# A change to a kernel

A Trainium2 kernel in raw Bass. Each change is traced through the code before it is run; then its result is given, and at the end why.

## The inputs

From the reference program:

~~~python
D_MODEL = 1024
BATCH = 1
SEQ = 4096
DEPTH = 1
CHUNK = 64
N_META = 16
WINDOW = 128
WIN_CHUNKS = WINDOW // CHUNK
HEAD_DIM = 64
N_Q_HEADS = 8
N_KV_HEADS = 2
Q_PER_KV = N_Q_HEADS // N_KV_HEADS
ATTN_WIDTH = N_Q_HEADS * HEAD_DIM
KV_WIDTH = N_KV_HEADS * HEAD_DIM
CONV_WIDTH = D_MODEL // 2
CONV_K = 3
N_BRANCH = 2
N_GROUPS = 4
EXPERTS_PER_GROUP = 8
N_EXPERTS = N_GROUPS * EXPERTS_PER_GROUP
TOP_K = 2
EXPERT_HIDDEN = D_MODEL // 2
LN_EPS = 1e-5
NEG_INF = -1e30
IN_WIDTHS = (ATTN_WIDTH, KV_WIDTH, KV_WIDTH, CONV_WIDTH, CONV_WIDTH, CONV_WIDTH, N_BRANCH * D_MODEL)
IN_COLS = sum(IN_WIDTHS)
IN_SPLITS = tuple(int(c) for c in np.cumsum(IN_WIDTHS)[:-1])
kernel_name = "hybrid_swa_sink_shortconv_hiermoe_deepnorm"
_drawn_inputs = setup_inputs
def setup_inputs(seed: int = 0) -> dict:
    key = jax.random.key(seed)
    ks = jax.random.split(key, 24)
    f32 = jnp.float32
    beta = (8.0 * DEPTH) ** -0.25
    nrm = lambda k, shape, s: jax.random.normal(k, shape, f32) * s
    D = D_MODEL
    col_scale = np.ones((IN_COLS,), np.float32)
    v0 = ATTN_WIDTH + KV_WIDTH
    col_scale[v0:v0 + KV_WIDTH] = beta
    w_in = nrm(ks[2], (DEPTH, D, IN_COLS), D ** -0.5) * jnp.asarray(col_scale)
    return {
        "x": nrm(ks[0], (BATCH, SEQ, D), 1.0),
        "meta_tokens": nrm(ks[1], (N_META, D), 1.0),
        "ln0_g": 1.0 + nrm(ks[3], (D,), 0.02),
        "ln0_b": nrm(ks[4], (D,), 0.02),
        "w_in": w_in,
        "attn_sinks": nrm(ks[5], (DEPTH, N_Q_HEADS), 1.0),
        "conv_w": nrm(ks[6], (DEPTH, CONV_K, CONV_WIDTH), CONV_K ** -0.5),
        "w_attn_out": nrm(ks[7], (DEPTH, ATTN_WIDTH, D), beta * ATTN_WIDTH ** -0.5),
        "w_conv_out": nrm(ks[8], (DEPTH, CONV_WIDTH, D), beta * CONV_WIDTH ** -0.5),
        "w_o": nrm(ks[9], (DEPTH, D, D), beta * D ** -0.5),
        "ln1_g": 1.0 + nrm(ks[10], (DEPTH, D), 0.02),
        "ln1_b": nrm(ks[11], (DEPTH, D), 0.02),
        "w_router_group": nrm(ks[12], (DEPTH, D, N_GROUPS), D ** -0.5),
        "b_router_group": nrm(ks[13], (DEPTH, N_GROUPS), 0.01),
        "w_router_expert": nrm(ks[14], (DEPTH, D, N_EXPERTS), D ** -0.5),
        "b_router_expert": nrm(ks[15], (DEPTH, N_EXPERTS), 0.01),
        "w_exp_gate": nrm(ks[16], (DEPTH, N_EXPERTS, D, EXPERT_HIDDEN), D ** -0.5),
        "w_exp_up": nrm(ks[17], (DEPTH, N_EXPERTS, D, EXPERT_HIDDEN), D ** -0.5),
        "w_exp_down": nrm(ks[18], (DEPTH, N_EXPERTS, EXPERT_HIDDEN, D), beta * EXPERT_HIDDEN ** -0.5),
        "ln2_g": 1.0 + nrm(ks[19], (DEPTH, D), 0.02),
        "ln2_b": nrm(ks[20], (DEPTH, D), 0.02),
    }
def setup_inputs(seed=0):
    import zlib
    import numpy as np
    out = dict(_drawn_inputs(seed))
    spreads = {}
    factors = {'meta_tokens': 64.0,
     'attn_sinks': 33.031,
     'b_router_group': 27.268,
     'b_router_expert': 22.361,
     'ln2_g': 8.065,
     'ln2_b': 8.377,
     'w_attn_out': 4.239}
    for name, (base, spread) in spreads.items():
        noise = np.random.default_rng([zlib.crc32(name.encode()), seed]).standard_normal(out[name].shape)
        drawn = base * np.exp(spread * noise) if base else spread * noise
        out[name] = __import__('jax').numpy.asarray(drawn.astype(out[name].dtype))
    for name, factor in factors.items():
        out[name] = (out[name] * factor).astype(out[name].dtype)
    return out
~~~

## The kernel

This version passes the check below. Parts that the changes do not touch are left out, as marked.

~~~python
import concourse.bass as bass
from concourse import mybir
from contextlib import ExitStack
import math
FP32 = mybir.dt.float32
F32R = mybir.dt.float32r
I32 = mybir.dt.int32
ALU = mybir.AluOpType
ACT = mybir.ActivationFunctionType
AX = mybir.AxisListType.X
P = 128
ALPHA = 2.0 ** 0.25
# ... lines 13 to 16 left out
HEADS = 8
PAIRS = HEADS // 2
TAPS = 3
TOK = 512
TILES = TOK // P
BOTH = 1024
NOWHERE = 65536.0
def hold(eng, sem, value):
    eng.wait_ge(sem, value)
    eng.nop(nofuse=True)
def layernorm_stats(v, rows, x, stats, moments, ln_step, step0, ln_moments):
    half = x.shape[1] // 2
# ... lines 29 to 36 left out
def mixer(nc, t, x, w_in, w_attn_out, w_conv_out, w_o, h1, logits):
    D = x.shape[1]
    S = x.shape[0]
    KD = D // P
# ... lines 41 to 45 left out
    META = t["meta"].shape[0]
    PREV = META + CHUNK
    KEYS = PREV + P
    G, E = t["w_rg"].shape[1], t["w_re"].shape[1]
# ... lines 50 to 98 left out
    with ExitStack() as ctx:
        def sb(name, shape, dt=FP32):
            return ctx.enter_context(nc.sbuf_tensor(name, shape, dt))
        def sem(name):
            return ctx.enter_context(nc.semaphore(name))
        raw = sb("raw", [P, RAW, D])
        w_hi = sb("w_hi", [P, 2, D], F32R)
        w_lo = sb("w_lo", [P, 2, D], F32R)
# ... lines 107 to 113 left out
        bias = sb("bias", [P, HEADS, KEYS])
# ... lines 115 to 125 left out
        ident = sb("ident", [P, P])
        g0, b0 = sb("ln0_gain", [P, D]), sb("ln0_bias", [P, D])
        g1, b1 = sb("ln1_gain", [P, D]), sb("ln1_bias", [P, D])
        stats = sb("stats", [P, 2, 6])
        moments = sb("moments", [P, TILES, 2])
        rstd = sb("rstd", [P, TILES, 1])
        minus_half = sb("minus_half", [P, 1])
        top = sb("top", [P, 4])
# ... lines 134 to 164 left out
        banks = [ctx.enter_context(nc.psum_tensor(f"bank{i}", [P, TOK], FP32)) for i in range(8)]
        pj = banks[0:2]
        quad = banks[2:6]
        tp = banks[6:8]
        with ExitStack() as c1, nc.Block() as block:
            def sem1(name):
                return c1.enter_context(nc.semaphore(name))
            meta_in, consts_in, x_in = sem1("meta_in"), sem1("consts_in"), sem1("x_in")
# ... lines 173 to 177 left out
            ident_ready, dist_ready = sem1("ident_ready"), sem1("dist_ready")
# ... lines 179 to 284 left out
            def _(a):
                for what, n in order:
# ... lines 287 to 297 left out
                    if kind == "k":
                        for tt in range(TILES):
                            ins = a.activation(kT[:, tt, 0:META], got, ACT.Copy)
                    elif kind == "v":
                        ins = a.activation(vmT[:, :], got, ACT.Copy)
                    elif kind == "cc":
                        ins = a.activation(work[2][:, 2 * i:2 * i + 2], got[:, META - 2:META], ACT.Copy)
                    else:
                        a.wait_ge(pj_taken, n)
                        for c in range(2):
                            ins = a.activation(u_tail[:, i, c:c + 1], got[:, META - 2 + c:META - 1 + c], ACT.Copy,
                                               scale=work[2][:, 2 * i + c:2 * i + c + 1])
# ... lines 310 to 383 left out
        with nc.Block() as block:
# ... lines 385 to 413 left out
            def _(po):
                def deviation(n, i1):
                    hold(po, ln_moments, n + 1)
                    rsqrt(po, P, moments[:, i1, :], rstd[:, i1, :], minus_half, ln_rstd, 2 * n)
                def scale(n, i1, rows, gain, shift):
# ... lines 419 to 439 left out
            def _(a):
                def split_hi(b, s):
                    uses = raw_uses(s, b) if s < N else raw_uses(0, b + 1)
                    a.wait_ge(raw_in[s % RAW], uses)
                    a.wait_ge(strip_done, b * N + s + 1)
                    a.activation(w_hi[:, s % 2, :], raw[:, s % RAW, :], ACT.Copy).then_inc(hi_ready, 1)
# ... lines 446 to 471 left out
                with a.Fori(0, BLOCKS) as b:
                    for s, (kind, i) in enumerate(strips):
# ... lines 474 to 488 left out
                        if 0 <= n < UNITS:
                            a.wait_ge(s_prep, b * UNITS + n + 1)
                            tt, half = n // 2, n % 2
                            for q in range(4):
                                hh = 4 * half + q
                                head = hh // 2 + 4 * (hh % 2)
                                a.activation(prob[:, n % 2, q, :], prob[:, n % 2, q, :], ACT.Exp,
                                             bias=neg_top[:, n % 2, q:q + 1],
# ... lines 497 to 512 left out
                        if kind == "out":
                            a.wait_ge(m_ready, b * KD + i + 1)
                            a.activation(mT_hi[:, i, :], work[2][:, 0:TOK], ACT.Copy).then_inc(mhi_ready, 1)
# ... lines 516 to 527 left out
            def _(v):
                def measure(n, i1, rows):
                    layernorm_stats(v, P, rows[:, i1, :], stats, moments[:, i1, :], ln_step, n, ln_moments)
                def normalize(n, i1, rows):
                    v.wait_ge(ln_moments, n + 1)
                    v.wait_ge(ln_rstd, 2 * n + 2)
                    v.tensor_scalar(rows[:, i1, :], rows[:, i1, :], moments[:, i1, 0:1], rstd[:, i1, 0:1],
                                    ALU.subtract, ALU.mult).then_inc(ln_normed, 1)
# ... lines 536 to 542 left out
                def take_logits(b, block_of):
                    v.wait_ge(lg_ready, b + 1)
                    v.tensor_tensor(logits[:, bass.ds(block_of * TILES, TILES), :],
                                    quad[1][:, 0:TILES * L].rearrange("p (t l) -> p t l", l=L),
                                    b_r[:, :].unsqueeze(1).to_broadcast([P, TILES, L]), ALU.add).then_inc(lg_taken, 1)
                v.sem_inc(lo_ready, RAW)
                v.sem_inc(strip_done, 2)
                v.sem_inc(pj_taken[0], 1)
                v.sem_inc(pj_taken[1], 1)
                v.sem_inc(wo_taken, 1)
                v.sem_inc(hx_lo, 1)
# ... lines 554 to 556 left out
                with v.Fori(0, BLOCKS) as b:
                    steps = [0]
                    def link(ins):
                        steps[0] += 1
                        ins.then_inc(dve_step, 1)
                        v.wait_ge(dve_step, b * DVE_STEPS + steps[0])
                    def split_lo(s):
                        v.wait_ge(hi_ready, b * N + s + 1)
                        v.tensor_tensor(w_lo[:, s % 2, :], raw[:, s % RAW, :], w_hi[:, s % 2, :].bitcast(FP32),
                                        ALU.subtract).then_inc(lo_ready, 1)
# ... lines 567 to 578 left out
                    for s, (kind, i) in enumerate(strips):
# ... lines 580 to 591 left out
                        if n >= 5 and n % 2 == 1 and (n - 5) // 2 < TILES:
                            tt = (n - 5) // 2
                            v.wait_ge(oThi_ready, b * TILES + tt + 1)
                            v.tensor_tensor(oT_lo[:, :, tt * P:(tt + 1) * P],
                                            quad[3][:, :].rearrange("p (k c) -> p k c", k=KA),
                                            oT_hi[:, :, tt * P:(tt + 1) * P].bitcast(FP32),
                                            ALU.subtract).then_inc(oTlo_ready, 1)
# ... lines 599 to 607 left out
                        if 0 <= n < UNITS:
                            tt, half = n // 2, n % 2
                            v.wait_ge(s_ready, b * UNITS + n + 1)
                            for g in range(2):
                                ins = v.scalar_tensor_tensor(
# ... lines 613 to 632 left out
                        if s > CONV0 and strips[s - 1][0] == "cb":
                            i1 = strips[s - 1][1]
                            v.wait_ge(zhi_ready, b * KC + i1 + 1)
                            v.tensor_tensor(zT_lo[:, i1, :], work[3][:, 0:TOK], zT_hi[:, i1, :].bitcast(FP32),
                                            ALU.subtract).then_inc(zlo_ready, 1)
# ... lines 638 to 655 left out
                        if kind == "cb":
# ... lines 657 to 659 left out
                            v.sem_inc(z_ready, 1)
                        if kind == "out":
# ... lines 662 to 670 left out
                            v.tensor_tensor(mT_lo[:, i, :], work[2][:, 0:TOK], mT_hi[:, i, :].bitcast(FP32),
                                            ALU.subtract).then_inc(mlo_ready, 1)
                        if kind == "wo" and i % 4 == 3:
# ... lines 674 to 676 left out
                            for tt in range(TILES):
# ... lines 678 to 681 left out
                                part = h[:, tt, half * TOK:(half + 1) * TOK]
                                v.scalar_tensor_tensor(out=part, in0=part, scalar=ALPHA, in1=quad[tt][:, :],
                                                       op0=ALU.mult, op1=ALU.add).then_inc(wo_taken, 1)
# ... lines 685 to 690 left out
                        if s in HX_AT:
# ... lines 692 to 695 left out
                            v.tensor_tensor(hT_lo[dst], tp[q % 2][:, :].rearrange("p (k c) -> p k c", k=4),
                                            hT_hi[dst].bitcast(FP32), ALU.subtract).then_inc(hx_lo, 1)
                    assert steps[0] == DVE_STEPS
                v.wait_ge(wo_taken, BLOCKS * 2 * TILES + 1)
                for i1 in range(TILES):
# ... lines 701 to 704 left out
                    v.scalar_tensor_tensor(out=rows, in0=rows, scalar=moments[:, i1, 0:1], in1=g1[:, :],
                                           op0=ALU.subtract, op1=ALU.mult).then_inc(ln_normed, 1)
                    v.wait_ge(ln_normed, n + 1)
                    v.wait_ge(ln_rstd, 2 * n + 2)
                    v.scalar_tensor_tensor(out=rows, in0=rows, scalar=rstd[:, i1, 0:1], in1=b1[:, :],
                                           op0=ALU.mult, op1=ALU.add).then_inc(ln_done, 1)
# ... lines 711 to 716 left out
            def _(pe):
                def product(out, hi, lo, x_hi, x_lo, first, last):
                    pe.matmul(out, hi, x_hi, start=first, stop=False)
                    pe.matmul(out, hi, x_lo, start=False, stop=False)
                    return pe.matmul(out, lo, x_hi, start=False, stop=last)
# ... lines 722 to 744 left out
                with pe.Fori(0, BLOCKS) as b:
                    pe.wait_ge(hx_lo, b * 2 * TILES + 1)
                    for s, (kind, i) in enumerate(strips):
# ... lines 748 to 795 left out
                        else:
# ... lines 797 to 800 left out
                            for part, (x_hi, x_lo, k0, ks) in enumerate(parts):
# ... lines 802 to 807 left out
                                mm.then_inc(strip_done if part == len(parts) - 1 else branch_ready, 1)
# ... lines 809 to 873 left out
def route(nc, t, logits, keep):
    NT = logits.shape[1]
    G, E = t["w_rg"].shape[1], t["w_re"].shape[1]
    EG = E // G
    L = G + E
    row_index, slot_weight, bounds, slot_tiles = keep
    MT = slot_tiles
    SECOND = TOK + NT * P
    with ExitStack() as ctx:
        def sb(name, shape, dt=FP32):
            return ctx.enter_context(nc.sbuf_tensor(name, shape, dt))
        def sem(name):
            return ctx.enter_context(nc.semaphore(name))
        before = sb("r_before", [P, P])
# ... lines 888 to 896 left out
        hot1, hot2, both = sb("r_hot1", [P, NT, E]), sb("r_hot2", [P, NT, E]), sb("r_both", [P, NT, E])
# ... lines 898 to 902 left out
        code, over_part, over_out = sb("r_code", [P, MT]), sb("r_over_part", [P, MT]), sb("r_over_out", [P, MT])
        second = sb("r_second", [P, MT])
        gap, gap_exp = sb("r_gap", [P, NT]), sb("r_gap_exp", [P, NT])
        earlier = sb("r_earlier", [P, NT, E])
        total = sb("r_total", [P, E])
# ... lines 908 to 912 left out
        OH = 8
        hot_lo, hot_hi = sb("r_hot_lo", [P, OH, P]), sb("r_hot_hi", [P, OH, MT])
        listed = sb("r_listed", [P, OH, 2, MT])
        ranks = [ctx.enter_context(nc.psum_tensor(f"r_rank{i}", [P, TOK], FP32)) for i in range(2)]
# ... lines 917 to 923 left out
        def number_tile(eng, j, made):
            if j >= OH:
                eng.wait_ge(hots_used, j - OH + 1)
            eng.tensor_scalar(hot_hi[:, j % OH, :], count_up[:, 0:MT], tile_of[:, j:j + 1], None,
                              ALU.is_equal).then_inc(made, 1)
        with nc.Block() as block:
            @block.gpsimd
            def _(po):
                steps = [0]
                def link(ins):
                    steps[0] += 1
                    ins.then_inc(po_step, 1)
# ... lines 936 to 951 left out
            def _(a):
# ... lines 953 to 957 left out
                for j in range(2 * NT):
# ... lines 959 to 964 left out
                    for q in range(2):
                        ins = a.activation(listed[:, j % OH, q, :], hot_hi[:, j % OH, :], ACT.Copy,
                                           scale=worth[:, j, q:q + 1])
                    ins.then_inc(worth_made, 1)
            @block.vector
            def _(v):
                steps = [0]
                def link(ins):
                    steps[0] += 1
# ... lines 974 to 979 stand in the diff
                def first_best(values, best, n, hot, tied):
                    link(v.tensor_tensor(tie[:, :, 0:n], values, over(best[:, :], n), ALU.is_equal))
                    link(v.tensor_tensor(tie[:, :, 0:n], tie[:, :, 0:n],
                                         desc[:, E - n:E].unsqueeze(1).to_broadcast([P, NT, n]), ALU.mult))
                    link(v.tensor_reduce(tied[:, :], tie[:, :, 0:n], AX, ALU.max))
# ... lines 985 to 987 left out
                v.tensor_tensor(gdiff[:, :, :], g_logits, over(gmax[:, :], G), ALU.subtract).then_inc(diff_ready, 1)
                first_best(g_logits, gmax, G, group, tied0)
                v.wait_ge(exp_ready, 1)
                link(v.tensor_reduce(gsum[:, :], gexp[:, :, :], AX, ALU.add))
# ... lines 992 to 995 left out
                link(v.tensor_reduce(inside[:, :, :], masked[:, :, :].rearrange("p t (g e) -> p t e g", g=G),
                                     AX, ALU.add))
                link(v.tensor_reduce(best1[:, :], inside[:, :, :], AX, ALU.max))
                first_best(inside[:, :, :], best1, EG, place1, tied1)
                link(v.scalar_tensor_tensor(out=inside[:, :, :], in0=place1[:, :, :], scalar=NEG_INF,
                                            in1=inside[:, :, :], op0=ALU.mult, op1=ALU.add))
                link(v.tensor_reduce(best2[:, :], inside[:, :, :], AX, ALU.max))
                v.tensor_tensor(gap[:, :], best2[:, :], best1[:, :], ALU.subtract).then_inc(diff_ready, 1)
                first_best(inside[:, :, :], best2, EG, place2, tied2)
                for hot, place in ((hot1, place1), (hot2, place2)):
                    ins = v.tensor_tensor(by_group(hot[:, :, :]), spread(group[:, :, :]),
                                          place[:, :, :].unsqueeze(2).to_broadcast([P, NT, G, EG]), ALU.mult)
                link(ins)
                v.tensor_tensor(both[:, :, :], hot1[:, :, :], hot2[:, :, :], ALU.add).then_inc(both_ready, 1)
# ... lines 1010 to 1042 left out
                link(v.tensor_scalar(first[:, :], first[:, :], float(P), None, ALU.mult))
                for q in range(2):
                    part = slice(q * half, (q + 1) * half)
                    link(v.tensor_tensor(earlier[:, part, :], earlier[:, part, :],
                                         ranks[q][:, :].rearrange("p (t e) -> p t e", e=E), ALU.add))
                link(v.tensor_tensor(earlier[:, :, :], earlier[:, :, :],
                                     first[:, :].unsqueeze(1).to_broadcast([P, NT, E]), ALU.add))
                for q, hot in enumerate((hot1, hot2)):
                    link(v.tensor_tensor(hot[:, :, :], hot[:, :, :], earlier[:, :, :], ALU.mult))
                    link(v.tensor_reduce(slot_f[:, q, :], hot[:, :, :], AX, ALU.add))
# ... lines 1053 to 1058 left out
                v.wait_ge(places_ready, 2)
                for j in range(2 * NT):
                    if j % 3:
                        number_tile(v, j, hi_made_dve)
                    if j >= OH:
                        v.wait_ge(hots_used, j - OH + 1)
# ... lines 1065 to 1083 stand in the diff
                pe.wait_ge(both_ready, 1)
                flat = both[:, :, :].rearrange("p t e -> p (t e)")
                for q in range(2):
                    pe.matmul(ranks[q][:, :], before[:, :], flat[:, q * TOK:(q + 1) * TOK], start=True, stop=True)
                    mm = pe.matmul(totals[q][:, :], ones[:, :], flat[:, q * TOK:(q + 1) * TOK], start=True, stop=True)
                mm.then_inc(counted, 1)
                for j in range(2 * NT):
                    pe.wait_ge(lo_made, j + 1)
                    pe.wait_ge(worth_made, j + 1)
                    mm = pe.matmul(ranks[0][:, 0:2 * MT], hot_lo[:, j % OH, :],
# ... lines 1094 to 1097 left out
                mm.then_inc(listed_up, 1)
def experts(nc, t, h1, out, keep):
    S, D = out.shape
    E, _, F = t["w_gate"].shape
    KD, KF = D // P, F // P
    row_index, slot_weight, bounds, MT = keep
# ... lines 1104 to 1109 stand in the diff
            w, j = (t["w_gate"], c) if c < GC else (t["w_up"], c - GC)
            return w[bass.ds(e, 1), j * KC * P:(j + 1) * KC * P, :].rearrange("o (k p) n -> p (o k) n", p=P)
        j = c - 2 * GC
        return t["w_down"][bass.ds(e, 1), j * P:(j + 1) * P, :].rearrange("o p n -> p (o n)")
    with ExitStack() as ctx:
        def sb(name, shape, dt=FP32):
            return ctx.enter_context(nc.sbuf_tensor(name, shape, dt))
        def sem(name):
            return ctx.enter_context(nc.semaphore(name))
        raw = sb("e_raw", [P, CH, D])
        w_hi, w_lo = sb("e_w_hi", [P, CH, D], F32R), sb("e_w_lo", [P, CH, D], F32R)
        rows = sb("e_rows", [P, D])
        xT_hi, xT_lo = sb("e_xT_hi", [P, KD, P], F32R), sb("e_xT_lo", [P, KD, P], F32R)
        act = sb("e_act", [P, F])
        prod = sb("e_prod", [P, F])
        aT_hi, aT_lo = sb("e_aT_hi", [P, KF, P], F32R), sb("e_aT_lo", [P, KF, P], F32R)
        base, both, done = sb("e_base", [P, D]), sb("e_both", [P, D]), sb("e_done", [P, D])
# ... lines 1127 to 1164 stand in the diff
                def load(e, c):
                    dst = raw[:, c, :]
                    if c < 2 * GC:
                        dst = dst.rearrange("p (k n) -> p k n", k=KC)
                    sp.dma_start(dst, chunk(e, c)).then_inc(raw_in[c], 16)
                for c in range(CH):
                    if c == GC:
                        sp.wait_ge(rows_in, 16)
                    load(0, c)
                for dst, row in ((gain, t["ln2_g"]), (shift, t["ln2_b"])):
                    sp.dma_start(dst[:, :], row.unsqueeze(0).to_broadcast([P, D])).then_inc(consts_in, 16)
                with sp.Fori(0, E - 1) as e:
                    for c in range(CH):
                        hold(sp, *split_count(e, c, False))
# ... lines 1179 to 1252 stand in the diff
                    for half in range(2):
                        a.wait_ge(t_ready, count + half + 1)
                        a.activation(xT_hi[:, 4 * half:4 * half + 4, :],
                                     tp[half][:, :].rearrange("p (k c) -> p k c", k=4), ACT.Copy).then_inc(t_hi, 1)
# ... lines 1257 to 1295 stand in the diff
                    for half in range(2):
                        v.wait_ge(t_hi, hi_count + half + 1)
                        part = slice(4 * half, 4 * half + 4)
                        v.tensor_tensor(xT_lo[:, part, :], tp[half][:, :].rearrange("p (k c) -> p k c", k=4),
                                        xT_hi[:, part, :].bitcast(FP32), ALU.subtract).then_inc(t_lo, 1)
                def split_lo(e, c):
# ... lines 1302 to 1357 stand in the diff
                    pe.matmul(out_p, hi, x_hi, start=first, stop=False)
                    pe.matmul(out_p, hi, x_lo, start=False, stop=False)
                    return pe.matmul(out_p, lo, x_hi, start=False, stop=last)
                def transposes(rows_count):
                    pe.wait_ge(rows_in, rows_count)
                    for half in range(2):
                        for k in range(4):
# ... lines 1365 to 1370 stand in the diff
                    span = pe.value_load(bounds[0:1, 4, bass.ds(e, 1)], min_val=1, max_val=BOTH * MT - 1)
                    lo, hi = span % BOTH, span // BOTH
# ... lines 1373 to 1380 stand in the diff
                                if k % KC == 0:
                                    pe.wait_ge(*split_count(e, c, False))
# ... lines 1383 to 1410 stand in the diff
    x2, out2 = x[0], out[0]
    S, D = x2.shape
    E = w_router_expert.shape[2]
    NT = S // P
    slot_tiles = 2 * NT + E + 1
    slot_tiles += slot_tiles % 2
    t = dict(meta=meta_tokens, ln0_g=ln0_g, ln0_b=ln0_b, ln1_g=ln1_g[0], ln1_b=ln1_b[0], ln2_g=ln2_g[0],
             ln2_b=ln2_b[0], sinks=attn_sinks[0], conv_w=conv_w[0], w_rg=w_router_group[0],
             b_rg=b_router_group[0], w_re=w_router_expert[0], b_re=b_router_expert[0],
             w_gate=w_exp_gate[0], w_up=w_exp_up[0], w_down=w_exp_down[0])
    h1 = nc.dram_tensor("h1_rows", [2 * (TOK + S), D], FP32).ap()
    with ExitStack() as ctx:
        def sb(name, shape, dt=FP32):
# ... lines 1424 to 1430 stand in the diff
_INS = ["x", "meta_tokens", "ln0_g", "ln0_b", "w_in", "attn_sinks", "conv_w", "w_attn_out", "w_conv_out", "w_o",
        "ln1_g", "ln1_b", "w_router_group", "b_router_group", "w_router_expert", "b_router_expert",
        "w_exp_gate", "w_exp_up", "w_exp_down", "ln2_g", "ln2_b"]
def kernel(**inputs):
    import numpy as _np
    import concourse.bacc as _bacc
# ... lines 1437 to 1449 left out
~~~

## The check

Each version is built for the chip and then run in the instruction-level simulator with its race detector on. The run must end, and the outputs must be finite and agree with the reference within bounds. A version can fail by a data race, a semaphore race, a deadlock, NaN or inf, wrong values, a read of memory that it has not written, or a refusal by the build. The simulator fills memory that was never written with NaN and refuses most reads of bytes that still belong to an earlier tile.

## Change 1, to the kernel above

~~~diff
--- before.py
+++ after.py
@@ -974,6 +974,9 @@
                     ins.then_inc(step, 1)
                     v.wait_ge(step, steps[0])
                 v.memset(ones[:, :], 1.0)
+                v.memset(slot_weight[:, 0:2], 0.0)
+                v.memset(row_index[:, 0:2, 0:2], 0)
+                v.memset(row_index[:, 0:2, 2:4], int(NOWHERE))
                 v.wait_ge(tables, 4)
                 def over(ap, n):
                     return ap.unsqueeze(2).to_broadcast([P, NT, n])
@@ -1065,19 +1068,19 @@
                     v.tensor_scalar(hot_lo[:, j % OH, :], count_up[:, :], in_tile[:, j:j + 1], None, ALU.is_equal)\
                      .then_inc(lo_made, 1)
                 v.wait_ge(listed_up, 1)
-                v.tensor_copy(slot_weight[:, :], ranks[0][:, MT:2 * MT])
+                v.tensor_copy(slot_weight[:, 2:], ranks[0][:, MT:2 * MT])
                 link(v.tensor_copy(code[:, :], ranks[0][:, 0:MT]))
-                v.tensor_copy(row_index[:, :, 1], code[:, :])
+                v.tensor_copy(row_index[:, 2:, 1], code[:, :])
                 v.tensor_scalar(over_out[:, :], code[:, :], float(SECOND), NOWHERE, ALU.is_lt, ALU.mult)
                 v.tensor_scalar(over_part[:, :], code[:, :], float(SECOND), NOWHERE, ALU.is_ge, ALU.mult)
                 link(v.tensor_scalar(second[:, :], code[:, :], float(SECOND), float(SECOND), ALU.is_ge, ALU.mult))
-                v.tensor_tensor(row_index[:, :, 0], code[:, :], second[:, :], ALU.subtract)
-                v.scalar_tensor_tensor(out=row_index[:, :, 3], in0=code[:, :], scalar=-float(SECOND + TOK),
+                v.tensor_tensor(row_index[:, 2:, 0], code[:, :], second[:, :], ALU.subtract)
+                v.scalar_tensor_tensor(out=row_index[:, 2:, 3], in0=code[:, :], scalar=-float(SECOND + TOK),
                                        in1=over_out[:, :], op0=ALU.add, op1=ALU.add)
                 link(v.scalar_tensor_tensor(out=over_part[:, :], in0=code[:, :], scalar=float(SECOND),
                                             in1=over_part[:, :], op0=ALU.add, op1=ALU.add))
                 link(v.tensor_scalar(code[:, :], code[:, :], 1.0, NOWHERE, ALU.is_lt, ALU.mult))
-                v.tensor_tensor(row_index[:, :, 2], over_part[:, :], code[:, :], ALU.add)
+                v.tensor_tensor(row_index[:, 2:, 2], over_part[:, :], code[:, :], ALU.add)
             @block.tensor
             def _(pe):
                 pe.wait_ge(tables, 4)
@@ -1104,6 +1107,7 @@
     least = 2 * S // P
     GC = KD * F // D
     CH = 3 * GC
+    DC = CH - 2 * GC
     KC = KD // GC
     def chunk(e, c):
         if c < 2 * GC:
@@ -1127,38 +1131,36 @@
         finished = sb("e_finished", [P, D])
         gain, shift = sb("e_gain", [P, D]), sb("e_shift", [P, D])
         stats, moments = sb("e_stats", [P, 2, 6]), sb("e_moments", [P, 2])
-        rstd, offset = sb("e_rstd", [P, 1]), sb("e_offset", [P, 1])
+        rstd = sb("e_rstd", [P, 1])
         minus_half = sb("e_minus_half", [P, 1])
         x_at, y_at, out_at = sb("e_x_at", [P, 1], I32), sb("e_y_at", [P, 2], I32), sb("e_out_at", [P, 1], I32)
         ident = sb("e_ident", [P, P])
         bank = [ctx.enter_context(nc.psum_tensor(f"e_bank{i}", [P, TOK], FP32)) for i in range(8)]
-        gate_p, up_p, aT_p, tp, yp = bank[0], bank[1], bank[2:4], bank[4:6], bank[6:8]
+        gate_p, up_p, aT_p, tp, yp = bank[0], bank[1], bank[2], bank[4:6], bank[6:8]
         raw_in = [sem(f"e_raw_in{c}") for c in range(CH)]
         hi_ready, lo_ready = sem("e_hi_ready"), sem("e_lo_ready")
         down_hi, down_lo = sem("e_down_hi"), sem("e_down_lo")
-        gate_ready = sem("e_gate_ready")
-        up_ready = sem("e_up_ready")
-        act_ready = sem("e_act_ready")
-        prod_ready = sem("e_prod_ready")
-        aT_up, aT_himade, a_ready = sem("e_aT_up"), sem("e_aT_himade"), sem("e_a_ready")
+        gate_ready, up_ready = sem("e_gate_ready"), sem("e_up_ready")
+        act_ready, prod_ready = sem("e_act_ready"), sem("e_prod_ready")
+        aT_ready, a_hi, a_ready = sem("e_aT_ready"), sem("e_a_hi"), sem("e_a_ready")
         rows_in, x_at_set = sem("e_rows_in"), sem("e_x_at_set")
         y_at_set, out_at_set = sem("e_y_at_set"), sem("e_out_at_set")
-        t_ready = sem("e_t_ready")
-        t_hi, t_lo = sem("e_t_hi"), sem("e_t_lo")
-        y_ready = sem("e_y_ready")
-        y_taken = sem("e_y_taken")
-        ident_ready = sem("e_ident_ready")
+        t_ready, t_hi, t_lo = sem("e_t_ready"), sem("e_t_hi"), sem("e_t_lo")
+        y_ready, y_taken = sem("e_y_ready"), sem("e_y_taken")
+        ident_ready, zeros_ready = sem("e_ident_ready"), sem("e_zeros_ready")
         consts_in = sem("e_consts_in")
         base_in, part_out, rows_out = sem("e_base_in"), sem("e_part_out"), sem("e_rows_out")
-        stats_made, moments_made, rstd_made, normed, gained = (
-            sem("e_stats_made"), sem("e_moments_made"), sem("e_rstd_made"), sem("e_normed"), sem("e_gained"))
-        def tiles_of(eng, e, values=2):
+        stats_made, moments_made, rstd_made, centred, finish = (
+            sem("e_stats_made"), sem("e_moments_made"), sem("e_rstd_made"), sem("e_centred"), sem("e_finish"))
+        def tiles_of(eng, e):
             return [eng.value_load(bounds[0:1, q, bass.ds(e, 1)], min_val=0, max_val=top)
-                    for q, top in ((0, MT - 1), (1, MT - 1), (2, MT))[0:values]]
+                    for q, top in ((0, MT - 1), (1, MT - 1), (2, MT))]
+        def count_tiles(eng):
+            return eng.value_load(bounds[0:1, 1, E - 1:E], min_val=least, max_val=MT - 2)
         def split_count(e, c, high):
             if c < 2 * GC:
                 return (hi_ready if high else lo_ready), e * 2 * GC + c + 1
-            return (down_hi if high else down_lo), e * (CH - 2 * GC) + c - 2 * GC + 1
+            return (down_hi if high else down_lo), e * DC + c - 2 * GC + 1 + DC
         with nc.Block() as block:
             @block.sync
             def _(sp):
@@ -1179,74 +1181,64 @@
                         load(e + 1, c)
             @block.gpsimd
             def _(po):
-                po.memset(minus_half[:, :], -0.5)
-                po.memset(both[:, :], 0.0).then_inc(rstd_made, 1)
-                po.memset(rstd[:, :], 0.0).then_inc(rstd_made, 1)
-                po.memset(offset[:, :], 0.0).then_inc(rstd_made, 1)
                 po.memset(ident[:, :], 0.0).then_inc(ident_ready, 1)
                 po.wait_ge(ident_ready, 1)
                 po.affine_select(out=ident[:, :], in_=ident[:, :], compare_op=ALU.not_equal, fill=1.0, base=0,
                                  pattern=[[-1, P]], channel_multiplier=1).then_inc(ident_ready, 1)
-                total = po.value_load(bounds[0:1, 1, E - 1:E], min_val=least, max_val=MT - 2)
+                po.memset(minus_half[:, :], -0.5)
+                total = count_tiles(po)
                 def gather_rows(g):
-                    hold(po, t_ready, g * 2 + 2)
-                    po.tensor_copy(x_at[:, :], row_index[:, bass.ds(g, 1), 0]).then_inc(x_at_set, 1)
+                    hold(po, t_ready, g * 2)
+                    po.tensor_copy(x_at[:, :], row_index[:, bass.ds(g + 2, 1), 0]).then_inc(x_at_set, 1)
                     hold(po, x_at_set, g + 1)
                     po.indirect_dma_start(out=rows[:, :], out_offset=None, in_=h1[0:TOK + S, :],
                                           in_offset=bass.IndirectOffsetOnAxis(ap=x_at[:, 0:1], axis=0))\
                       .then_inc(rows_in, 16)
                     hold(po, rows_in, g * 16 + 16)
                 def gather_base(g):
-                    po.tensor_copy(y_at[:, :], row_index[:, bass.ds(g, 1), 1:3].rearrange("p o q -> p (o q)"))\
+                    po.tensor_copy(y_at[:, :], row_index[:, bass.ds(g + 2, 1), 1:3].rearrange("p o q -> p (o q)"))\
                       .then_inc(y_at_set, 1)
-                    hold(po, y_at_set, g + 1)
+                    hold(po, y_at_set, g + 2)
                     po.indirect_dma_start(out=base[:, :], out_offset=None, in_=h1[:, :],
                                           in_offset=bass.IndirectOffsetOnAxis(ap=y_at[:, 0:1], axis=0))\
                       .then_inc(base_in, 16)
                 def store_part(g):
-                    hold(po, y_taken, g * 2 + 4)
+                    hold(po, y_taken, g * 2 + 6)
                     po.indirect_dma_start(out=h1[:, :],
                                           out_offset=bass.IndirectOffsetOnAxis(ap=y_at[:, 1:2], axis=0),
                                           in_=both[:, :], in_offset=None,
                                           bounds_check=h1.shape[0] - 1, oob_is_err=False).then_inc(part_out, 16)
                 def deviation(g):
-                    po.tensor_copy(out_at[:, :], row_index[:, bass.ds(g, 1), 3]).then_inc(out_at_set, 1)
-                    hold(po, moments_made, g + 1)
+                    hold(po, moments_made, g + 2)
                     po.tensor_scalar(rstd[:, :], moments[:, 1:2], LN_EPS / (ALPHA * ALPHA), None, ALU.add)\
                       .then_inc(rstd_made, 1)
-                    hold(po, rstd_made, g * 3 + 4)
+                    hold(po, rstd_made, g * 2 + 5)
                     po.tensor_tensor(rstd[:, :], rstd[:, :], minus_half[:, :], ALU.pow).then_inc(rstd_made, 1)
-                    hold(po, rstd_made, g * 3 + 5)
-                    po.tensor_scalar(offset[:, :], moments[:, 0:1], rstd[:, 0:1], -1.0, ALU.mult, ALU.mult)\
-                      .then_inc(rstd_made, 1)
                 def store_rows(g):
-                    hold(po, normed, g + 2)
-                    po.tensor_tensor(done[:, :], done[:, :], gain[:, :], ALU.mult).then_inc(gained, 1)
-                    hold(po, rows_out, g * 16 + 16)
-                    hold(po, gained, g * 2 + 4)
-                    po.tensor_tensor(finished[:, :], done[:, :], shift[:, :], ALU.add).then_inc(gained, 1)
-                    hold(po, gained, g * 2 + 5)
-                    hold(po, out_at_set, g + 1)
+                    po.tensor_copy(out_at[:, :], row_index[:, bass.ds(g + 2, 1), 3]).then_inc(out_at_set, 1)
+                    hold(po, out_at_set, g + 3)
+                    hold(po, finish, g + 3)
                     po.indirect_dma_start(out=out[:, :],
                                           out_offset=bass.IndirectOffsetOnAxis(ap=out_at[:, 0:1], axis=0),
                                           in_=finished[:, :], in_offset=None,
                                           bounds_check=S - 1, oob_is_err=False).then_inc(rows_out, 16)
                 gather_rows(0)
-                gather_base(0)
+                gather_base(-1)
                 po.indirect_dma_start(out=finished[:, :], out_offset=None, in_=h1[:, :],
                                       in_offset=bass.IndirectOffsetOnAxis(ap=y_at[:, 0:1], axis=0))\
                   .then_inc(rows_out, 16)
                 gather_rows(1)
-                po.wait_ge(consts_in, 32)
                 with po.Fori(0, total) as g:
                     gather_rows(g + 2)
-                    store_part(g)
-                    deviation(g)
+                    store_rows(g - 2)
+                    store_part(g - 1)
+                    deviation(g - 1)
                     hold(po, part_out, g * 16 + 16)
-                    gather_base(g + 1)
-                    store_rows(g)
-                hold(po, base_in, total * 16 + 16)
-                hold(po, rows_out, total * 16 + 16)
+                    gather_base(g)
+                store_rows(total - 2)
+                deviation(total - 1)
+                store_rows(total - 1)
+                hold(po, rows_out, total * 16 + 48)
             @block.scalar
             def _(a):
                 def evacuate(count):
@@ -1257,39 +1249,30 @@
                 def split_hi(e, c):
                     a.wait_ge(raw_in[c], e * 16 + 16)
                     a.activation(w_hi[:, c, :], raw[:, c, :], ACT.Copy).then_inc(split_count(e, c, True)[0], 1)
-                def normalise(rstds, scaled):
-                    a.wait_ge(rstd_made, rstds + 3)
-                    a.wait_ge(gained, scaled + 1)
-                    a.activation(done[:, :], both[:, :], ACT.Identity, bias=offset[:, 0:1], scale=rstd[:, 0:1])\
-                     .then_inc(normed, 1)
-                total = a.value_load(bounds[0:1, 1, E - 1:E], min_val=least, max_val=MT - 2)
+                a.sem_inc(down_hi, DC)
                 for c in range(2 * GC):
                     if c == GC:
-                        evacuate(2)
+                        evacuate(0)
                     split_hi(0, c)
                 with a.Fori(0, E) as e:
-                    lo, hi, swap = tiles_of(a, e, 3)
+                    lo, hi, swap = tiles_of(a, e)
                     with a.Fori(lo, hi) as g:
-                        with a.If(g == lo):
-                            a.wait_ge(y_ready, g * 2 + 2)
-                            for c in range(2 * GC, CH):
-                                split_hi(e, c)
-                        normalise(g * 3, g * 2)
                         a.wait_ge(gate_ready, g + 1)
                         a.activation(act[:, :], gate_p[:, :], ACT.Silu).then_inc(act_ready, 1)
                         with a.If(g == swap):
                             for c in range(GC):
                                 split_hi(e + 1, c)
-                        for j in range(KF):
-                            if j == 2:
-                                evacuate(g * 2 + 4)
-                            a.wait_ge(aT_up, g * KF + j + 1)
-                            a.activation(aT_hi[:, j, :], aT_p[j % 2][:, 0:P], ACT.Copy).then_inc(aT_himade, 1)
+                        evacuate(g * 2 + 2)
                         with a.If(g == swap):
-                            a.wait_ge(up_ready, g + 1)
                             for c in range(GC, 2 * GC):
                                 split_hi(e + 1, c)
-                normalise(total * 3, total * 2)
+                        a.wait_ge(aT_ready, g + 1)
+                        a.activation(aT_hi[:, :, :], aT_p[:, :].rearrange("p (k c) -> p k c", k=KF), ACT.Copy)\
+                         .then_inc(a_hi, 1)
+                        with a.If(g == lo):
+                            a.wait_ge(y_ready, g * 2 + 2)
+                            for c in range(2 * GC, CH):
+                                split_hi(e, c)
             @block.vector
             def _(v):
                 def evacuate(hi_count):
@@ -1302,56 +1285,68 @@
                     v.wait_ge(*split_count(e, c, True))
                     v.tensor_tensor(w_lo[:, c, :], raw[:, c, :], w_hi[:, c, :].bitcast(FP32), ALU.subtract)\
                      .then_inc(split_count(e, c, False)[0], 1)
-                v.sem_inc(act_ready, 1)
-                v.sem_inc(t_ready, 2)
-                v.sem_inc(y_ready, 2)
+                def add_base(g):
+                    v.wait_ge(base_in, g * 16 + 32)
+                    for half in range(2):
+                        v.wait_ge(y_ready, g * 2 + 3 + half)
+                        part = slice(half * TOK, (half + 1) * TOK)
+                        v.scalar_tensor_tensor(out=both[:, part], in0=yp[half][:, :],
+                                               scalar=slot_weight[:, bass.ds(g + 2, 1)], in1=base[:, part],
+                                               op0=ALU.mult, op1=ALU.add).then_inc(y_taken, 1)
+                    for half in range(2):
+                        v.wait_ge(y_taken, g * 2 + 5 + half)
+                        ins = v.bn_stats(stats[:, half, :], both[:, half * TOK:(half + 1) * TOK])
+                    ins.then_inc(stats_made, 1)
+                    hold(v, stats_made, g + 2)
+                    v.bn_aggr(moments[:, :], stats[:, :, :]).then_inc(moments_made, 1)
+                def normalise(g):
+                    v.wait_ge(moments_made, g + 3)
+                    v.scalar_tensor_tensor(out=done[:, :], in0=both[:, :], scalar=moments[:, 0:1], in1=gain[:, :],
+                                           op0=ALU.subtract, op1=ALU.mult).then_inc(centred, 1)
+                    v.wait_ge(centred, g + 3)
+                    v.wait_ge(rstd_made, g * 2 + 6)
+                    v.wait_ge(rows_out, g * 16 + 48)
+                    v.scalar_tensor_tensor(out=finished[:, :], in0=done[:, :], scalar=rstd[:, 0:1],
+                                           in1=shift[:, :], op0=ALU.mult, op1=ALU.add).then_inc(finish, 1)
+                total = count_tiles(v)
+                v.memset(aT_hi[:, :, :].bitcast(FP32), 0.0)
+                v.memset(aT_lo[:, :, :].bitcast(FP32), 0.0).then_inc(a_ready, 1)
+                for c in range(2 * GC, CH):
+                    v.memset(w_hi[:, c, :].bitcast(FP32), 0.0)
+                    v.memset(w_lo[:, c, :].bitcast(FP32), 0.0).then_inc(down_lo, 1)
+                v.memset(both[:, :], 0.0)
+                v.memset(moments[:, :], 0.0).then_inc(moments_made, 1)
+                v.memset(rstd[:, :], 0.0).then_inc(rstd_made, 2)
                 v.sem_inc(y_taken, 2)
-                v.sem_inc(gained, 3)
+                v.wait_ge(consts_in, 32)
                 for c in range(2 * GC):
                     if c == GC:
                         evacuate(0)
                     split_lo(0, c)
                 with v.Fori(0, E) as e:
-                    lo, hi, swap = tiles_of(v, e, 3)
-                    def splits(down, ahead):
-                        if down:
-                            with v.If(g == lo):
-                                for c in down:
-                                    split_lo(e, 2 * GC + c)
+                    lo, hi, swap = tiles_of(v, e)
+                    with v.Fori(lo, hi) as g:
                         with v.If(g == swap):
-                            for c in ahead:
+                            for c in range(GC):
                                 split_lo(e + 1, c)
-                    with v.Fori(lo, hi) as g:
-                        splits((0, 1, 2), (0, 1, 2))
-                        v.wait_ge(act_ready, g + 2)
+                        v.wait_ge(act_ready, g + 1)
                         v.wait_ge(up_ready, g + 1)
-                        for j in range(KF):
-                            part = slice(j * P, (j + 1) * P)
-                            v.tensor_tensor(prod[:, part], up_p[:, part], act[:, part], ALU.mult)\
-                             .then_inc(prod_ready, 1)
-                        for j in range(KF):
-                            if j == 2:
-                                evacuate(g * 2 + 2)
-                            if j == KF - 1:
-                                splits((3,), (3,))
-                            v.wait_ge(aT_himade, g * KF + j + 1)
-                            v.tensor_tensor(aT_lo[:, j, :], aT_p[j % 2][:, 0:P], aT_hi[:, j, :].bitcast(FP32),
-                                            ALU.subtract).then_inc(a_ready, 1)
-                        splits((), range(GC, 2 * GC))
-                        v.wait_ge(base_in, g * 16 + 16)
-                        v.wait_ge(normed, g + 1)
-                        for half in range(2):
-                            v.wait_ge(y_ready, g * 2 + 3 + half)
-                            part = slice(half * TOK, (half + 1) * TOK)
-                            v.scalar_tensor_tensor(out=both[:, part], in0=yp[half][:, :],
-                                                   scalar=slot_weight[:, bass.ds(g, 1)], in1=base[:, part],
-                                                   op0=ALU.mult, op1=ALU.add).then_inc(y_taken, 1)
-                        for half in range(2):
-                            v.wait_ge(y_taken, g * 2 + 3 + half)
-                            ins = v.bn_stats(stats[:, half, :], both[:, half * TOK:(half + 1) * TOK])
-                        ins.then_inc(stats_made, 1)
-                        hold(v, stats_made, g + 1)
-                        v.bn_aggr(moments[:, :], stats[:, :, :]).then_inc(moments_made, 1)
+                        v.tensor_tensor(prod[:, :], up_p[:, :], act[:, :], ALU.mult).then_inc(prod_ready, 1)
+                        evacuate(g * 2 + 2)
+                        normalise(g - 2)
+                        with v.If(g == swap):
+                            for c in range(GC, 2 * GC):
+                                split_lo(e + 1, c)
+                        v.wait_ge(a_hi, g + 1)
+                        v.tensor_tensor(aT_lo[:, :, :], aT_p[:, :].rearrange("p (k c) -> p k c", k=KF),
+                                        aT_hi[:, :, :].bitcast(FP32), ALU.subtract).then_inc(a_ready, 1)
+                        add_base(g - 1)
+                        with v.If(g == lo):
+                            for c in range(2 * GC, CH):
+                                split_lo(e, c)
+                normalise(total - 2)
+                add_base(total - 1)
+                normalise(total - 1)
             @block.tensor
             def _(pe):
                 def product(out_p, hi, lo, x_hi, x_lo, first, last):
@@ -1365,6 +1360,18 @@
                             c = (4 * half + k) * P
                             mm = pe.transpose(tp[half][:, k * P:(k + 1) * P], rows[:, c:c + P], ident[:, :])
                         mm.then_inc(t_ready, 1)
+                def down(g, splits):
+                    pe.wait_ge(a_ready, g + 2)
+                    pe.wait_ge(y_taken, g * 2 + 4)
+                    for j in range(KF):
+                        pe.wait_ge(down_lo, splits + j + 1)
+                        for half in range(2):
+                            w = slice(half * TOK, (half + 1) * TOK)
+                            mm = product(yp[half][:, :], aT_hi[:, j, :], aT_lo[:, j, :],
+                                         w_hi[:, 2 * GC + j, w], w_lo[:, 2 * GC + j, w], j == 0, j == KF - 1)
+                            if j == KF - 1:
+                                mm.then_inc(y_ready, 1)
+                total = count_tiles(pe)
                 pe.wait_ge(ident_ready, 2)
                 transposes(16)
                 with pe.Fori(0, E) as e:
@@ -1373,8 +1380,6 @@
                     with pe.Fori(lo, hi) as g:
                         pe.wait_ge(t_lo, g * 2 + 2)
                         for out_p, c0, ready in ((gate_p, 0, gate_ready), (up_p, GC, up_ready)):
-                            if c0 == 0:
-                                pe.wait_ge(act_ready, g + 1)
                             for k in range(KD):
                                 c = c0 + k // KC
                                 w = slice((k % KC) * F, (k % KC + 1) * F)
@@ -1383,28 +1388,13 @@
                                 mm = product(out_p[:, 0:F], xT_hi[:, k, :], xT_lo[:, k, :], w_hi[:, c, w],
                                              w_lo[:, c, w], k == 0, k == KD - 1)
                             mm.then_inc(ready, 1)
-                        def product_transposed(q):
-                            pe.wait_ge(prod_ready, g * KF + q + 1)
-                            if q >= 2:
-                                pe.wait_ge(a_ready, g * KF + q - 1)
-                            pe.transpose(aT_p[q % 2][:, 0:P], prod[:, q * P:(q + 1) * P], ident[:, :])\
-                              .then_inc(aT_up, 1)
                         transposes(g * 16 + 32)
-                        product_transposed(0)
-                        product_transposed(1)
-                        product_transposed(2)
-                        pe.wait_ge(y_taken, g * 2 + 2)
+                        down(g - 1, (e + (g - lo + BOTH - 1) // BOTH) * DC)
+                        pe.wait_ge(prod_ready, g + 1)
                         for j in range(KF):
-                            if j == 1:
-                                product_transposed(3)
-                            pe.wait_ge(*split_count(e, 2 * GC + j, False))
-                            pe.wait_ge(a_ready, g * KF + j + 1)
-                            for half in range(2):
-                                w = slice(half * TOK, (half + 1) * TOK)
-                                mm = product(yp[half][:, :], aT_hi[:, j, :], aT_lo[:, j, :],
-                                             w_hi[:, 2 * GC + j, w], w_lo[:, 2 * GC + j, w], j == 0, j == KF - 1)
-                                if j == KF - 1:
-                                    mm.then_inc(y_ready, 1)
+                            mm = pe.transpose(aT_p[:, j * P:(j + 1) * P], prod[:, j * P:(j + 1) * P], ident[:, :])
+                        mm.then_inc(aT_ready, 1)
+                down(total - 1, E * DC)
 def encoder_block(nc, x, meta_tokens, ln0_g, ln0_b, w_in, attn_sinks, conv_w, w_attn_out, w_conv_out, w_o,
                   ln1_g, ln1_b, w_router_group, b_router_group, w_router_expert, b_router_expert,
                   w_exp_gate, w_exp_up, w_exp_down, ln2_g, ln2_b, out):
@@ -1424,7 +1414,7 @@
             return ctx.enter_context(nc.sbuf_tensor(name, shape, dt))
         logits = sb("logits", [P, NT, w_router_group.shape[2] + E])
         mixer(nc, t, x2, w_in[0], w_attn_out[0], w_conv_out[0], w_o[0], h1, logits)
-        keep = (sb("row_index", [P, slot_tiles, 4], I32), sb("slot_weight", [P, slot_tiles]),
+        keep = (sb("row_index", [P, slot_tiles + 2, 4], I32), sb("slot_weight", [P, slot_tiles + 2]),
                 sb("bounds", [P, 5, E], I32), slot_tiles)
         route(nc, t, logits, keep)
         experts(nc, t, h1, out2, keep)
~~~

### Trace

1. The diff, in order.
 - route, start of vector: three memsets on `slot_weight[:, 0:2]` and `row_index[:, 0:2, ...]`.
 - route, end: the writes shift to columns `2:`.
 - experts: `DC = CH - 2*GC`. `offset` goes, `aT_p` becomes one bank, the semaphores are renamed, `count_tiles` is added, and `split_count` for down gains `+ DC`.
 - gpsimd: gathers use `g + 2`, part, deviation and row stores run one or two tiles late, and gain and shift leave it.
 - scalar: `normalise` goes, splits are reordered, one aT evacuation.
 - vector: `add_base` and `normalise` are added, with zero memsets and a delayed schedule.
 - tensor: `down(g - 1, ...)` runs inside tile g, with a last one after the loop.
 - keep: both tensors grow by two columns.

2. Sizes. D=1024, F=512, KD=8, KF=4, GC=8*512/1024=4, CH=12, DC=4, KC=2. S=4096 gives NT=32, E=32, MT=98. `row_index` grows by 32 bytes and `slot_weight` by 8; `e_offset` goes. `ranks[0][:, MT:2*MT]` is 98 wide and `slot_weight[:, 2:]` is 98. Shapes agree.

3. Padding values. Columns 0 and 1 stand for tiles -2 and -1. Gather index (column 1) is 0, so `h1[0]` is read. Part and out indices are 65536: above `h1.shape[0]-1` = 9215 and above S-1, so dropped by `bounds_check`. The memset of 0:2 covers indices 0 and 1 and of 2:4 covers 2 and 3. int 65536 in I32 is exact in fp32. Does h1 row 0 hold written bytes? The old code's empty slots had code 0 and gathered row 0 also through `row_index[...,1]`; its writer lies in left-out lines of the mixer, and the new read adds no other row.

4. Is `finished` initial gather legal? It uses `y_at` after `gather_base(-1)`, whose hold is `y_at_set >= 0 + 0`: g=-1 gives `g + 2` = 1, and the copy made it 1. Index 0 is used. `rows_out` becomes 16.

5. gpsimd counts.
 - `gather_rows(0)`: hold t_ready 0, fine. x_at_set 1, rows_in 16.
 - `gather_rows(1)`: t_ready 2, from `transposes(16)`. `gather_rows(g+2)`: t_ready 2g+4. Tensor has done transposes 0 to g+1, giving 2(g+2). Rows are overwritten after transposition. The last, g=total-1, gathers total+1 ≤ MT-1 = 97, column 99 of 100. In range.
 - `store_rows(g-2)`: out_at_set g+1 against copy count g+1. finish g+1. rows_out: the copy rewrites `out_at` while the prior scatter of g-3 might still read it.
 The last point is a question. The hold on rows_out for g-3: vector `normalise(g-2)` waits rows_out >= g*16+16, which covers initial plus stores -2..g-3 (g of them): 16+16g. `store_rows` copies `out_at` before its `finish` hold. Does anything before it order the previous scatter's completion on Pool? In iteration g, before the copy come `gather_rows(g+2)` holds: t_ready 2g+4, meaning transposes(g+1), which sits inside PE tile g after its t_lo wait on 2g+2.

6. Follow that chain. Scatter of g-3 is issued by Pool in iteration g-1. t_lo 2g+2 means evacuate of tile g by vector, performed in vector tile g-1 by `evacuate((g-1)*2+2)`, which comes before `normalise(g-3)` in tile g-1. `normalise(g-3)` waits rows_out 16g, i.e. stores through g-4 only. PE tile g also waits, for gate and up, on lo splits, not on normalise at iteration g. Transposes(g+1) of PE also wait on `rows_in`, and its tp overwrite is guarded by t_lo 2g+2. Vector tile g `normalise(g-2)` waits for g-3's completion, but `finish` is held after the copy. So t_ready 2g+4 does not require scatter g-3 to be complete.

7. Other orderings before the copy in iteration g. Iteration g-1 of Pool after `store_rows(g-3)`: `store_part(g-2)` holds y_taken 2g+2; `deviation(g-2)` holds moments_made g; then `hold(po, part_out, (g-1)*16+16)`; then `gather_base(g-1)`. The part scatter was issued later than the rows scatter on the same Pool queue. The Trainium skill's DMA page says nothing orders DMAs across the 16 engines, but its semaphore write is a strongly ordered write that lands after every earlier write from that SDMA engine, and on SWDGE all 16 engines post. Then iteration g: `gather_rows(g+2)` holds x_at_set and rows_in g*16+48, an awaited DMA later in the queue.

8. Whether an unfinished scatter still needs `out_at`: on SWDGE the Q7 cores compute the descriptors from the indices while processing the instruction. The old code: `deviation(g)` copied to `out_at` while scatter g-1 had been issued; before it came gather_rows(g+2), `store_part(g)` with y_taken 2g+4, and only later `hold(po, rows_out, g*16+16)`. Vector's `normed` waits in the old chain did not name rows_out either. So the old copy also preceded the hold on `rows_out` for the previous scatter; the new code has the same access pair with similar held DMAs between. This pair closes by that comparison with equal structure: in both, the same Pool queue issues scatter, later awaited DMAs, then the copy.

9. `y_at` copy in `gather_base(g)` follows `part_out` g*16+16: stores -1..g-1 is g+1 of them, full. Base gather: is `base` still read? y_taken 2(g-1)+6 = 2g+4 covers initial 2 plus add_base(-1..g-1), 2(g+1). Full. At g=0, `gather_base(-1)` base_in 16; `add_base(-1)` waits 16. Good.

10. `deviation(g-1)` rewrites rstd: moments_made g+1 against initial 1 + `add_base(-1)`. At g=0 it needs 1, which the memset alone gives. Count after add_base(-1) is 2. Deviation(g-1) needs moments of g-1: bn_aggr count 1+(g+1)=g+2. The hold is `g + 2` inside `deviation(g)`, so for g-1 it is g+1, one short of g+2?

11. Count again: is the memset's increment and `add_base(-1)`'s both there? `v.memset(moments).then_inc(moments_made, 1)` gives 1. add_base(-1): 2. add_base(g-1): g+2. `normalise(g)` waits g+3 for tile g, which matches (1 + g+2 aggregations). `deviation(g)` holds g+2, matching only tile g-1's aggregation. Does `hold(po, y_taken, ...)` cover it? `store_part(g-1)` needs only both halves of `both` written, prior to bn_stats and bn_aggr. So Pool may read `moments[:, 1:2]` while vector's bn_aggr for g-1 writes it.

12. Test at g=1. Vector tile 1: `add_base(0)` raises y_taken to 5, 6, then bn_stats twice, hold, bn_aggr. Pool: store_part(0) holds y_taken 6, issues a scatter, then deviation(0) holds moments_made 2, already met by add_base(-1). Pool's `tensor_scalar(rstd, moments)` needs 3. Nothing else stands between: bn_stats of two 512 halves and a semaphore hop against descriptor generation of an indirect scatter. Unordered on any timing: the detector sees a read and a write of `moments` with no order. The last `deviation(total-1)` follows `store_rows(total-2)`, whose `finish` total+1 also precedes add_base(total-1); it holds moments_made total+1, met by tile total-2, and even lacks a y_taken hold, so stale variance is possible.

13. The rstd side: initial 2, deviation(-1) adds 2. Deviation(g) second hold 2g+5: at g=-1 it is 3, reached by memset 2 plus 1. `normalise(g)` 2g+6: at -1, 4. Correct. normalise(-2): rstd_made 2, moments 1, rows_out 16, centred 1, finish 1. Correct.

14. PE, briefly: `down(-1)`: a_ready 1, y_taken 2, down_lo 1..4 from memsets. splits for g=lo: e*4 + 0 (BOTH-1)//BOTH=0; for g>lo, (e+1)*4. Good. w_hi down split waits y_ready 2g+2 = down(g-1) done. prod rewrite: vector waits act_ready g+1, up_ready g+1, PE after the transposes of g-1. act overwritten by ACT tile g while vector prod g-1 reads it: ACT waits gate_ready g+1, and PE's transposes g-1 waited prod_ready g. Closed. aT_hi overwritten: aT_ready g+1 follows down(g-1). Closed. Final rows_out: 16+16(total+2)=total*16+48. Closed.

15. The schedule otherwise terminates. The finding is the short count in `deviation`: Pool reads `moments` for tile g with no wait on that tile's bn_aggr. The forecast is a data race on `e_moments`, met in the first iterations; stale variance would follow only if the detector did not stop the run.

Verdict before the run: it fails with a data race (chance of passing: 4 in 100).

### Result

The version failed with a data race.

~~~text
RaceCondition: Single-core race (core 0)
WRITE(e_moments) without proper synchronization with prior op READ(e_moments) which is Pool instruction #380, but this WRITE is only synchronized with Pool instructions through #373.
Prior Instruction I-5753 :  PL TensorScalarPtr out=[dt.float32@e_rstd_set:[[1, 128], [1, 1]]] in=[dt.float32@e_moments_set+1:[[2, 128], [1, 1]], 0.000007071067811865476] op0=AluOpType.add reverse0=False op1=AluOpType.bypass reverse1=False apply_transpose=False is_tensor_scalar_addr=False is_scalar_tensor_tensor=False is_tensor_tensor_scan=False negate_second_output=False  update:S[e_rstd_made]++1
Current Instruction I-6201 : DVE BNStatsAggregate out=[dt.float32@e_moments_set:[[2, 128], [1, 2]]] in=[dt.float32@e_stats_set:[[12, 128], [1, 12]]]  update:S[e_moments_made]++1
~~~

## Trying a fix

Steps 10 to 12 found it: `deviation` is one short, so Pool instruction #380 reads `e_moments` unordered with that tile's `BNStatsAggregate`. The hold must count g + 3. Beyond step 8, the last `store_rows` copies `out_at` with no awaited DMA after the previous scatter; `finish` supplies that order.

~~~diff
--- before.py
+++ after.py
@@ -1210,5 +1210,5 @@
                                           bounds_check=h1.shape[0] - 1, oob_is_err=False).then_inc(part_out, 16)
                 def deviation(g):
-                    hold(po, moments_made, g + 2)
+                    hold(po, moments_made, g + 3)
                     po.tensor_scalar(rstd[:, :], moments[:, 1:2], LN_EPS / (ALPHA * ALPHA), None, ALU.add)\
                       .then_inc(rstd_made, 1)
@@ -1216,7 +1216,7 @@
                     po.tensor_tensor(rstd[:, :], rstd[:, :], minus_half[:, :], ALU.pow).then_inc(rstd_made, 1)
                 def store_rows(g):
+                    hold(po, finish, g + 3)
                     po.tensor_copy(out_at[:, :], row_index[:, bass.ds(g + 2, 1), 3]).then_inc(out_at_set, 1)
                     hold(po, out_at_set, g + 3)
-                    hold(po, finish, g + 3)
                     po.indirect_dma_start(out=out[:, :],
                                           out_offset=bass.IndirectOffsetOnAxis(ap=out_at[:, 0:1], axis=0),
~~~

With g + 3 the read follows `bn_aggr` of tile g, and `normalise(g)` waits for `rstd_made` before `add_base(g + 1)` writes `moments` again. No cycle arises: `store_part` already needs that tile's `add_base`, and at g = -1 the count is 2. Holding `finish` first implies `rows_out` through the previous scatter. The remaining risk is a second fault in the delayed schedule or in a left-out line that the first race hid. Chance of passing: 84 in 100.

The patched version ran through, but was refused by a rule of the check.

~~~text
negative_wait: it waits on a semaphore against a negative constant, or a register that may be negative, for which a chip waits for ever: leave such a wait out: ['PE_tmp_6448', 'PE_tmp_6457', 'PE_tmp_6466', 'PE_tmp_6475']
loaded_wait: it waits on a semaphore against a value that is loaded from memory and that nothing bounds; a chip waits for ever on a negative one: load it with value_load(min_val=, max_val=), which asserts them, or wait against max(value, 0): ['PE_tmp_6448', 'PE_tmp_6457', 'PE_tmp_6466', 'PE_tmp_6475']
~~~

### A second try, on top of the first

The first fault is gone: the patched version ran through, and a rule then refused four waits on PE. They fit the four `pe.wait_ge(down_lo, splits + j + 1)` of `down` in the loop. There `splits` is `(e + (g - lo + BOTH - 1) // BOTH) * DC`, with `lo` loaded from `bounds`. By the code it yields e * DC or (e + 1) * DC, but the rule finds no lower bound through `g - lo`. A repair can order the same splits without a loaded value. The weights of expert e are all split when `down_lo` reaches (e + 2) * DC, and vector does so at the end of tile `lo`. One wait for that count after `aT_ready` covers every later `down`; one wait for DC covers the zero weights of `down(-1)`.

~~~diff
--- before.py
+++ after.py
@@ -1361,9 +1361,8 @@
                             mm = pe.transpose(tp[half][:, k * P:(k + 1) * P], rows[:, c:c + P], ident[:, :])
                         mm.then_inc(t_ready, 1)
-                def down(g, splits):
+                def down(g):
                     pe.wait_ge(a_ready, g + 2)
                     pe.wait_ge(y_taken, g * 2 + 4)
                     for j in range(KF):
-                        pe.wait_ge(down_lo, splits + j + 1)
                         for half in range(2):
                             w = slice(half * TOK, (half + 1) * TOK)
@@ -1374,4 +1373,5 @@
                 total = count_tiles(pe)
                 pe.wait_ge(ident_ready, 2)
+                pe.wait_ge(down_lo, DC)
                 transposes(16)
                 with pe.Fori(0, E) as e:
@@ -1390,10 +1390,11 @@
                             mm.then_inc(ready, 1)
                         transposes(g * 16 + 32)
-                        down(g - 1, (e + (g - lo + BOTH - 1) // BOTH) * DC)
+                        down(g - 1)
                         pe.wait_ge(prod_ready, g + 1)
                         for j in range(KF):
                             mm = pe.transpose(aT_p[:, j * P:(j + 1) * P], prod[:, j * P:(j + 1) * P], ident[:, :])
                         mm.then_inc(aT_ready, 1)
-                down(total - 1, E * DC)
+                        hold(pe, down_lo, e * DC + 2 * DC)
+                down(total - 1)
 def encoder_block(nc, x, meta_tokens, ln0_g, ln0_b, w_in, attn_sinks, conv_w, w_attn_out, w_conv_out, w_o,
                   ln1_g, ln1_b, w_router_group, b_router_group, w_router_expert, b_router_expert,
~~~

The new count depends only on `e` and constants, so it cannot be negative. In tile `lo` the splits need `y_ready` of `down(g - 1)`, `aT_ready` and the transposes, all issued by PE before the new hold, so no cycle closes. The next expert's splits wait for a later `down`, so no increment overtakes the count. In further tiles of an expert the hold is already met. Remaining risk: the hold at the end of the PE loop body, and an expert without tiles. Chance of passing: 88 in 100.

The patched version passed the check.

The run confirms the pair of patches: no race on `e_moments` and no refused wait remains (not run on a chip). The short count is cured, but the last patch over-orders. At the end of an expert's first tile PE waits for all its down splits, so they can no longer overlap the next tile's gate and up matmuls. The moved `finish` hold was never tested alone, so its need is unproven. The new count also needs every expert to have at least one tile, as the counts of `split_count` already did; the values of `bounds` that decide this are set in left-out lines of `route`.

## Why change 1 failed

Before the change `hold(po, moments_made, g + 1)` was exact, since no initial increment and no padding tile raised the semaphore. The rule is in the message and in the Trainium skill's overview, which calls unsynchronised concurrent access to the same memory a real hazard. A chip could normalise a real tile with the preceding tile's variance (not run). On the padding tile the stale value is harmless, as its rows are dropped.

The second fault falls under the check's own rule: a wait value loaded from memory must be bounded, since a chip waits for ever on a negative one. By the trace's arithmetic `splits` never is negative, so here the form of the expression was refused, not a value that a chip would meet. Before the change PE waited on `split_count(e, 2 * GC + j, False)`, which depends on no loaded value.

The trace in hindsight. Steps 10 to 12 decided it. Step 12 tested g=1; by the count in step 10 the short hold already bites at g=0, in `deviation(-1)`.

Step 4 is false in "`y_at_set >= 0 + 0`": `hold(po, y_at_set, g + 2)` at g=-1 asks for 1, as the same sentence goes on to say.

Step 8 closed the `out_at` copy by likeness to the old code. Its "later awaited DMAs, then the copy" is false for the last tile: the copy in `store_rows(total - 1)` has no awaited DMA after the preceding scatter. The patched version moves `hold(po, finish, g + 3)` ahead of the copy, which orders it after that scatter through `rows_out`. Whether the former order would be flagged was not run.

Step 14 had the values of `splits` right, but did not ask whether the check could bound a wait computed from a loaded `lo`; the race hid that refusal. Step 3 left the writer of `h1` row 0 to left-out lines.

To carry over. When work on a tile is delayed and a padding tile is added, recount each semaphore as initial increments plus those of each tile from the padding tile on, and compare every consumer of the same count: here `normalise` waited for g + 3 and `deviation` for g + 2. Where a wait count contains a difference of loaded values, make its lower bound visible, for example with `max(value, 0)`, or do without the loaded value, even where the arithmetic comes out non-negative.
